# A change to a kernel

A Trainium2 kernel in raw Bass. Each change is traced through the code before it is run; then its result is given, and at the end why.

## The inputs

From the reference program:

~~~python
D_MODEL = 1024
BATCH = 1
SEQ = 256
DEPTH = 2
GRID_W = 64
CTX_LEN = 256
N_MIXERS = 2
N_HEADS = 16
N_KV_HEADS = 4
HEAD_DIM = D_MODEL // N_HEADS
GROUP = N_HEADS // N_KV_HEADS
Q_DIM = N_HEADS * HEAD_DIM
KV_DIM = N_KV_HEADS * HEAD_DIM
WINDOW = 128
BLOCK = 128
ROPE_THETA = 10000.0
ROPE_QUARTER = HEAD_DIM // 4
CONV_WIDTH = 3
D_FF = 2816
N_MOD = 9
RMS_EPS = 1e-6
NEG_INF = -1e30
HALF_STEP = 0.5
DEPTH_2 = 1
HEAD_DIM_2 = 64
ROPE_DIM = HEAD_DIM_2 // 4
ROPE_THETA_2 = 500000.0
NORM_EPS = 1e-6
ATTN_SCALE = HEAD_DIM_2 ** -0.5
NSA_HEADS = 8
NSA_GROUPS = 2
NSA_REP = NSA_HEADS // NSA_GROUPS
CMP_LEN = 32
CMP_STRIDE = 16
CMP_HIDDEN = 256
SEL_BLOCK = 64
SEL_TOPN = 8
WINDOW_2 = 512
WIN_QBLOCK = 128
NSA_QCHUNK = 64
MOBA_HEADS = 8
MOBA_BLOCK = 256
MOBA_TOPK = 3
MOBA_QCHUNK = 16
PAD_MULT = 256
D_FF_2 = ((-(-8 * D_MODEL // 3)) + 255) // 256 * 256
PLE_DIM = 256
IN_COLS = sum(IN_SPLITS)
IN_CUTS = tuple(int(c) for c in np.cumsum(IN_SPLITS)[:-1])
def setup_inputs(seed=0):
    out = dict(first_inputs(seed))
    for name, value in second_inputs(seed + 1).items():
        if name != "x":
            out[name + "_2"] = value
    return out
def setup_inputs(seed=0):
    import zlib
    import numpy as np
    out = dict(_drawn_inputs(seed))
    spreads = {}
    factors = {'attn_sink': 8.0,
     'nsa_q_gain_2': 7.18,
     'nsa_kc_gain_2': 8.0,
     'nsa_ks_gain_2': 8.0,
     'nsa_kw_gain_2': 8.0,
     'nsa_pe_k_2': 8.0,
     'nsa_pe_v_2': 3.951,
     'moba_q_gain_2': 7.178,
     'moba_k_gain_2': 8.0,
     'g_ple_2': 3.98}
    for name, (base, spread) in spreads.items():
        noise = np.random.default_rng([zlib.crc32(name.encode()), seed]).standard_normal(out[name].shape)
        drawn = base * np.exp(spread * noise) if base else spread * noise
        out[name] = __import__('jax').numpy.asarray(drawn.astype(out[name].dtype))
    for name, factor in factors.items():
        out[name] = (out[name] * factor).astype(out[name].dtype)
    return out
~~~

## The kernel

This version passes the check below. Parts that the changes do not touch are left out, as marked.

~~~python
from collections import namedtuple
from contextlib import ExitStack
import concourse.bass as bass
from concourse import mybir
F32 = mybir.dt.float32
F32R = mybir.dt.float32r
I32 = mybir.dt.int32
ALU = mybir.AluOpType
ACT = mybir.ActivationFunctionType
P = 128
D = 1024
NC = D // P
S = 256
T2 = 2 * S
D_FF = 2816
FFN_HALVES = (10, 12)
HID = max(FFN_HALVES)
assert sum(FFN_HALVES) * P == D_FF
N_MOD = 9
# ... lines 20 to 26 left out
PI_SAFE = 3.1415925
PARTS = ((0, 0), (0, 1), (1, 0))
N_FIRST = 2 * NC
N_MODS = 2 * N_MOD * NC
NT = 14
# ... lines 32 to 38 stand in the diff
    def phase(name, ul, elems, src=None, at=0, cols=COLS[X]):
        first[name] = len(units)
        for n in ul:
            units.append(Unit(name, n, src or name, at + n, elems, cols))
    def ffn(f, gu, dn):
        n0, n1 = FFN_HALVES
        if f < 3:
            k = APART[f]
            phase(f"gu{f}ax", range(k), UNIT, gu)
            phase(f"gu{f}az", range(k), UNIT, gu, cols=COLS[Z])
            phase(f"gu{f}a", range(k, n0), UNIT, gu, cols=BOTH)
            phase(f"dn{f}a", range(NC), n0 * P, dn + "a", cols=BOTH)
            phase(f"gu{f}b", range(n1), UNIT, gu, n0, BOTH)
            phase(f"dn{f}bx", range(NC), n1 * P, dn + "b")
            phase(f"dn{f}bz", range(NC), n1 * P, dn + "b", cols=COLS[Z])
        else:
            phase(f"gu{f}a", range(n0), UNIT, gu)
            phase(f"dn{f}a", range(NC), n0 * P, dn + "a")
            phase(f"gu{f}b", range(n1), UNIT, gu, n0)
            phase(f"dn{f}b", range(NC), n1 * P, dn + "b")
# ... lines 59 to 66 left out
    phase("attn_kvx", range(2), UNIT, "attn_kv")
    phase("attn_q", range(NC // 2), UNIT)
    phase("attn_kvz", range(2), UNIT, "attn_kv", cols=COLS[Z])
    phase("attn_o", range(NC // 2), UNIT)
    ffn(3, "gu11", "dn11")
    phase("w_in_a", range(8), UNIT)
    phase("w_in_b", range(2), UNIT)
    phase("w_in_c", range(2), UNIT)
    phase("w_in_d", range(8), UNIT)
    phase("w_up", range(4), UNIT)
    phase("w_out", range(4), UNIT)
    ffn(4, "gu2", "dn2")
    phase("ple_gate", range(4), UNIT)
    phase("ple_proj", range(1), UNIT)
    return units, first
UNITS, FIRST = weight_units()
COUNT = {name: sum(u.phase == name for u in UNITS) for name in FIRST}
def phase_units(*names):
    return [u for name in names for u in range(FIRST[name], FIRST[name] + COUNT[name])]
def numbered(units, start=0):
# ... lines 87 to 93 stand in the diff
assert made == N_MODS
def mods_by(u):
    return sum(len(g) for v, g in MOD_OF.items() if v < u)
GU = [f"gu{f}{h}" for f in range(5) for h in "ab"] + [f"gu{f}a{s}" for f in range(3) for s in "xz"]
GATED = numbered(sorted(phase_units("conv_cux", "conv_cuz", *GU)))
HALVED = numbered(sorted(phase_units("conv_b", *GU)))
CONV = numbered(phase_units("conv_cux", "conv_cuz"))
def halves_by(tile, *names):
    return max(HALVED[u] + 1 for u in phase_units(*[n for n in names if n in FIRST]) if UNITS[u].ul == tile)
def sum_out(o):
    return 2 * o + 1
def sum_in(i):
    return 2 * i if i < 7 else i + 6
def build(nc, t, out, vec_at):
    pe, dve, act, sp, pool = nc.tensor, nc.vector, nc.scalar, nc.sync, nc.gpsimd
# ... lines 109 to 111 left out
    def sem(name):
        return nc.alloc_semaphore(name)
# ... lines 114 to 126 left out
    tok = sb("tok", [P, 9])
    stats = sb("stats", [P, 5, 64])
    y = sb("y", [P, NC, T2])
    mod_raw = [sb(f"mod_raw{j}", [P, D]) for j in range(2)]
    mod_sb = sb("mod_sb", [P, N_MODS, 2])
    cond = sb("cond", [P, NC, 2])
    ab = sb("ab", [P, 2, NC, 2])
    ps_g = mem.enter_context(nc.psum_tensor("ps_g", [P, 4, 512], F32))
    ps_s = mem.enter_context(nc.psum_tensor("ps_s", [P, 4, 512], F32))
# ... lines 136 to 139 left out
    h1 = [sb(f"h{j}", [P, NC, T2], F32R, b1) for j in range(2)]
    wide = sb("wide", [P, 2, 2, S + 2], F32, b1)
    cond_b = sb("cond_b", [P, 2, D], F32, b1)
    early1 = ExitStack()
    w_scale = [y[:].rearrange("p a (b n) -> p (a b) n", n=P).rearrange("p (m k) n -> p m k n", m=4),
               sb("w_scale", [P, 4, NC, P], F32, early1)[:]]
    w_shift = sb("w_shift", [P, NC, D], F32, early1)
# ... lines 147 to 153 left out
    hid1 = [sb(f"hid{j}", [P, HID, T2], F32R, b1) for j in range(2)]
# ... lines 155 to 177 left out
    b_mod = vecs[:, vec_at["b_mod"]:vec_at["b_mod"] + 2 * N_MODS].rearrange("p (m s) -> p m s", s=2)
    dump = ps_s[:, 2:4, :].rearrange("p a n -> p (a n)")
# ... lines 180 to 198 left out
    def mod_at(layer, k):
        a = (layer * N_MOD + k) * NC
        return mod_sb[:, a:a + NC, :]
    def g_at(layer, n):
        a = vec_at["norm_g"] + (layer * 6 + n) * 2 * NC
        return vecs[:, a:a + 2 * NC].rearrange("p (c s) -> p c s", s=2)
    def compress_w(kv, jp):
        if kv == 1:
            return yt[:, jp, :]
        if jp < 8:
            return x[:, jp, S:T2]
        return mod_raw[(jp - 8) // 4][:, S * (jp % 4):S * (jp % 4) + S]
    IN = [(0, 0, 0), (0, 3, 2), (0, 6, 4), (1, 0, 0), (1, 3, 2), (1, 6, 4)]
    IN2 = {6: "g_mix", 7: "g_ffn", 8: "g_ple"}
    OUT = [(0, 2, 1, 0.5), (0, 5, 3, 1.0), (0, 8, 5, 0.5), (1, 2, 1, 0.5), (1, 5, 3, 1.0), (1, 8, 5, 0.5)]
    def stream_of(u):
        return Z if UNITS[u].cols == COLS[Z] else X
    def slot(p, s):
        return pair_slots[p % 2][:, :, COLS[s]]
# ... lines 218 to 224 stand in the diff
        "outz": ("v01", "23", "Vab", "cd", ""),
        "kvq": ("v", "01", "23", "V", "ab", "cd", ""),
    }
    Item = namedtuple("Item", "q k n mask sink neg_sink weight v tile half qt first last open close")
    items1, items2 = [], []
    for tile in range(NC):
        for half in range(2):
            head = (tile // 4) * 8 + half * 4 + tile % 4
            kvh = head // 4
            for qt in range(2):
                rws = slice(half * HD, (half + 1) * HD)
                items1.append(Item(
                    q1[rws, tile, qt * P:(qt + 1) * P], k1[rws, kvh // 2, :], T2, band[:, qt, :],
# ... lines 238 to 240 left out
    for tile in range(4):
        for half in range(2):
            head = half * 4 + tile
            rws = slice(half * HD, (half + 1) * HD)
            for qt in range(2):
# ... lines 246 to 251 left out
                for b, (kt_, vc_) in enumerate(((12, 0), (13, P))):
# ... lines 253 to 255 left out
    for j in range(4):
        for half in range(2):
            rws = slice(half * HD, (half + 1) * HD)
# ... lines 259 to 268 left out
            closed.append(n)
            n += it.close
        return Attention(items, hid, b, kept, closed)
    att1 = attention_plan(items1, hid1, 0, 0)
# ... lines 273 to 279 stand in the diff
    cond_in = sem("cond_in")
    scale_in = [sem(f"scale_in{j}") for j in range(2)]
    shift_in = [sem(f"shift_in{j}") for j in range(NC)]
    raw_in = [sem(f"raw_in{j}") for j in range(2)]
    mod_in = [sem(f"mod_in{j}") for j in range(2)]
    hi_made, lo_made = sem("hi_made"), sem("lo_made")
# ... lines 286 to 292 stand in the diff
        [sem(f"{n}_{s}") for s in "xz"]
        for n in ("sq_made", "sq_added", "sums_done", "var_made", "std_made", "rstd_made", "spread"))
    ab_made = sem("ab_made")
    n_mult, n_shift, n_high, n_low, o_scaled, o_mult, o_added = (
        [sem(f"{n}_{s}") for s in "xz"]
        for n in ("n_mult", "n_shift", "n_high", "n_low", "o_scaled", "o_mult", "o_added"))
    conv_mid = sem("conv_mid")
    conv_step = sem("conv_step")
    pads_made = sem("pads_made")
    rot_turned, rot_made, rot_step = sem("rot_turned"), sem("rot_made"), sem("rot_step")
    neg_made = sem("neg_made")
    i_scores, i_top, i_max, i_exp, i_total, i_sum, i_normed, i_turned, i_copied, i_out, i_half, i_kept, i_sink = (
        sem(n) for n in ("i_scores", "i_top", "i_max", "i_exp", "i_total", "i_sum", "i_normed", "i_turned", "i_copied",
                         "i_out", "i_half", "i_kept", "i_sink"))
    gn_hi, gn_lo = sem("gn_hi"), sem("gn_lo")
    flat_made = sem("flat_made")
    angle_step, sines_made = sem("angle_step"), sem("sines_made")
    br_logits, br_sig, br_turned, br_copied, br_made = (
        sem(n) for n in ("br_logits", "br_sig", "br_turned", "br_copied", "br_made"))
    r_square, r_summed, r_var, r_std, r_rows, r_spread, r_normed = (
        sem(n) for n in ("r_square", "r_summed", "r_var", "r_std", "r_rows", "r_spread", "r_normed"))
    r_swapped, r_cos, r_sin, r_rotated = (sem(n) for n in ("r_swapped", "r_cos", "r_sin", "r_rotated"))
    c_first, c_hidden, c_turned, c_hid_c, c_second = (
        sem(n) for n in ("c_first", "c_hidden", "c_turned", "c_hid_c", "c_second"))
    kc_copied, vc_copied, kc_squared, kc_summed, kc_var, kc_std, kc_step, kc_swapped, kc_made = (
        sem(n) for n in ("kc_copied", "vc_copied", "kc_squared", "kc_summed", "kc_var", "kc_std", "kc_step",
                         "kc_swapped", "kc_made"))
    merge_a, merge_sum, merge_hi, merge_lo = (sem(n) for n in ("merge_a", "merge_sum", "merge_hi", "merge_lo"))
    p_hi, p_lo = sem("p_hi"), sem("p_lo")
    pair_done, pair_mult, pair_added = sem("pair_done"), sem("pair_mult"), sem("pair_added")
    def sync_program():
        for dst, src in ((vecs[:], t["vecs"]), (mats[:], t["mats"]), (swap2[:], t["swap2"])):
            sp.dma_start(dst, src).then_inc(consts_in, 16)
        sp.dma_start(cond_b[:], t["cond"].partition_broadcast(P)).then_inc(cond_in, 16)
# ... lines 327 to 342 stand in the diff
                sp.dma_start(mod_raw[g % 2][:], t["w_mod"][g]).then_inc(mod_in[g % 2], 16)
        for pair in range(NC // 2):
            two = slice(2 * pair, 2 * pair + 2)
            sp.wait_ge(pair_added, pair + 1)
            sp.dma_start(out[:, two, :], x[:, two, 0:S]).then_inc(stored, 16)
# ... lines 348 to 354 stand in the diff
                for k in range(NC):
                    mm = pe.matmul(ps_g[0:2, n, :], cond[:, k, :], w_scale[n][:, :, k, :],
                                   start=(k == 0), stop=(k == NC - 1))
                mm.then_inc(by_pe, 1)
                pe.wait_ge(copied_by_pe, n + 1)
                for m in range(4):
# ... lines 361 to 367 stand in the diff
                    mm = pe.matmul(ps_s[:, s, S + j:S + j + 1], pair_of(ssum, s)[:, a, j * P:(j + 1) * P],
                                   ones[:, 0:1], start=(a == 0), stop=(a == 1))
            mm.then_inc(sums_done[s], 1)
        def spread_out(r, s):
            pe.wait_ge(rstd_made[s], r + 1)
            for j in range(2):
                mm = pe.matmul(ps_s[:, s, j * P:(j + 1) * P],
                               tok[:, 4 * s + 2 + j:4 * s + 3 + j].to_broadcast([P, P]), ident, start=True, stop=True)
            mm.then_inc(spread[s], 1)
        def rstd(r, s):
            sums(r, s)
            spread_out(r, s)
        def normed(i, s):
            return lambda k: pe.wait_ge(n_low[s], 4 * i + k // 2 + 1)
        def feature_unit(u, acts, kc, mt, ready=None, beside=None):
            w = [w_[u % 2][:, 0:kc * mt * P].rearrange("p (k n) -> p k n", k=kc) for w_ in (w_hi, w_lo)]
            cs = UNITS[u].cols
# ... lines 385 to 398 left out
        def token_unit(u, acts, beside=None):
# ... lines 400 to 402 left out
            for i in range(UNITS[u].cols.start // P, UNITS[u].cols.stop // P):
                for k in range(NC):
                    if beside is not None:
                        beside(i * NC + k)
                    for n, (wp, ap) in enumerate(PARTS):
                        mm = pe.matmul(ps_g[:, 2 * (u % 2) + i // 2, S * (i % 2):S * (i % 2) + S],
# ... lines 409 to 411 left out
        def feature_phase(name, acts, kc, mt, ready=None, beside=None):
            for n, u in enumerate(phase_units(name)):
                feature_unit(u, acts, kc, mt, ready if n == 0 else None,
                             None if beside is None else lambda at, n=n: beside(n, at))
        def norms_at(s, o, sums_o, spread_o, i, sums_i, spread_i):
            def beside(n, at):
                if (n, at) == sums_o:
                    sums(sum_out(o), s)
                if (n, at) == spread_o:
                    spread_out(sum_out(o), s)
                if (n, at) == sums_i:
                    sums(sum_in(i), s)
                if (n, at) == spread_i:
                    spread_out(sum_in(i), s)
            return beside
# ... lines 427 to 433 stand in the diff
                              norms_at(Z, i - 1, (0, 12), (1, 0), i, (4, 6), (4, 14)))
                feature_phase(f"gu{f}az", h, NC, 2, normed(i, Z))
            feature_phase(f"gu{f}a", h, NC, 2, normed(i, X) if f >= 3 else None)
            feature_phase(f"dn{f}a", hid, n0, 1, lambda k: pe.wait_ge(
                half_lo, halves_by(k, f"gu{f}a", f"gu{f}ax", f"gu{f}az")))
            feature_phase(f"gu{f}b", h, NC, 2)
            by_tile = lambda k: pe.wait_ge(half_lo, halves_by(k, f"gu{f}b"))
            if f < 3:
                o = (0, 2, 3)[f]
                feature_phase(f"dn{f}bx", hid, n1, 1, by_tile)
                feature_phase(f"dn{f}bz", hid, n1, 1, None,
                              norms_at(X, o, (1, 1), (1, 9), o + 1, (4, 11), (5, 3)))
            else:
                feature_phase(f"dn{f}b", hid, n1, 1, by_tile)
        def conv():
            feature_phase("conv_cux", h1, NC, 2, normed(1, X), norms_at(Z, 0, (0, 12), (1, 0), 1, (4, 10), (5, 1)))
            feature_phase("conv_cuz", h1, NC, 2, normed(1, Z))
            feature_phase("conv_b", h1, NC, 2)
            b = HALVED[FIRST["conv_b"]]
            feature_phase("conv_outx", hid1, NC, 2, lambda k: pe.wait_ge(half_lo, b + k // 2 + 1))
# ... lines 454 to 461 left out
        def attention(a):
            N = len(a.items)
            def scores(i):
# ... lines 465 to 467 left out
                pe.matmul(ps_g[:, i % 3, 0:it.n], it.q, it.k, start=True, stop=True).then_inc(i_scores, 1)
# ... lines 469 to 478 left out
            def outputs(i):
# ... lines 480 to 482 left out
                if it.open and a.closed[i] >= 2:
                    pe.wait_ge(i_kept, a.kept + a.closed[i] - 1)
# ... lines 485 to 497 left out
            pe.wait_ge(i_kept, a.kept + a.items[-1].tile + 1)
# ... lines 499 to 622 left out
        def up_phase():
            for u in phase_units("w_up"):
# ... lines 625 to 627 left out
                for m in range(2):
                    for src in range(2):
                        for k in range(4):
                            for n, (wp, ap) in enumerate(PARTS):
                                mm = pe.matmul(ps_g[:, 2 * (u % 2) + m, src * S:(src + 1) * S],
# ... lines 633 to 635 left out
        def ple():
            feature_phase("ple_gate", h2, NC, 2, normed(8, X))
            u = FIRST["ple_proj"]
# ... lines 639 to 641 left out
            pe.wait_ge(lo_made, 2 * u + 2)
            for pair in range(NC // 2):
                for m in (2 * pair, 2 * pair + 1):
                    for k in range(2):
                        for n, (wp, ap) in enumerate(PARTS):
# ... lines 647 to 657 stand in the diff
        ffn(2, 3, h1, hid1)
        attn_layer()
        rstd(sum_out(4), X)
        rstd(sum_in(5), X)
        ffn(3, 5, h1, hid1)
        rstd(sum_out(5), X)
        rstd(sum_in(6), X)
# ... lines 665 to 668 left out
        attention(att2)
        up_phase()
        feature_phase("w_out", h2, NC, 2, lambda k: pe.wait_ge(merge_lo, k // 2 + 1))
        rstd(sum_in(7), X)
        ffn(4, 7, h2, hid2)
# ... lines 674 to 699 stand in the diff
                cols = slice(n * half, (n + 1) * half)
                dve.wait_ge(hi_made, 2 * u + n + 1)
                dve.tensor_tensor(w_lo[u % 2][:, cols], w_raw[u % 2][:, cols], w_hi[u % 2][:, cols].bitcast(F32),
                                  ALU.subtract).then_inc(lo_made, 1)
# ... lines 704 to 710 stand in the diff
            dve.tensor_scalar(var, ps_s[:, s, S:S + 2], 1.0 / D, EPS, ALU.mult, ALU.add).then_inc(var_made[s], 1)
            dve.wait_ge(std_made[s], r + 1)
            dve.reciprocal(rstd, var).then_inc(rstd_made[s], 1)
        def spread_of(s):
            return ps_s[:, s:s + 1, 0:S].to_broadcast([P, 2, S])
        def mods_there(layer, k):
            needed = 2 * ((layer * N_MOD + k + 1) * NC - N_FIRST)
            if needed > 0:
                dve.wait_ge(mod_step, needed)
        def root_out(o, s):
            if s == X:
                layer, k, n, weight = OUT[o]
                mods_there(layer, k)
# ... lines 724 to 731 stand in the diff
                                         ALU.add, ALU.mult).then_inc(ab_made, 1)
            root(sum_in(i), s)
        def out_pairs(o, s, pairs):
            for p in pairs:
# ... lines 736 to 738 left out
                dve.tensor_tensor(slot(p, s), slot(p, s), spread_of(s), ALU.mult).then_inc(o_mult[s], 1)
# ... lines 740 to 743 left out
        def in_mult(i, s, p):
            if p == 0:
                dve.wait_ge(spread[s], sum_in(i) + 1)
            if p >= 2:
                dve.wait_ge(n_low[s], 4 * i + p - 1)
            if i < 6:
                dve.tensor_tensor(slot(p, s), x[:, 2 * p:2 * p + 2, COLS[s]], spread_of(s),
                                  ALU.mult).then_inc(n_mult[s], 1)
# ... lines 752 to 767 left out
        def beside(code, o, i, s, h):
            if "v" in code:
                root_out(o, s)
            out_pairs(o, s, [int(c) for c in code if c.isdigit()])
            if "V" in code:
                root_in(i, s)
            for p in range(4):
                if "abcd"[p] in code:
                    in_pair(i, s, h, p)
# ... lines 777 to 781 left out
        def turn_of(u, hid=None, keep_off=False):
# ... lines 783 to 786 left out
            if ph[:2] == "gu":
# ... lines 788 to 790 left out
                dve.tensor_tensor(prod[:, j, cs], gate_tmp[:, j, cs], ps_g[:, 2 * j + 1, cs],
                                  ALU.mult).then_inc(evac, 1)
            elif ph[:7] == "conv_cu":
# ... lines 794 to 796 left out
                dve.tensor_tensor(wide[:, j, s, 1:S + 1], gate_tmp[:, j, cs], ps_g[:, 2 * j + 1, cs],
                                  ALU.mult).then_inc(evac, 1)
            elif ph == "conv_b":
                dve.wait_ge(unit_done, u + 1)
                dve.wait_ge(half_lo, HALVED[u])
                dve.tensor_tensor(prod[:], y[:, 2 * ul:2 * ul + 2, :], ps_g[:, 2 * j:2 * j + 2, :],
                                  ALU.mult).then_inc(evac, 1)
            elif ph == "dn4a" or ph[:2] == "dn" and ph[3] == "b":
                d = x[:, ul, cs] if ph[2] == "4" else y[:, ul, cs]
                dve.wait_ge(unit_done, u + 1)
                if ph == "dn4b":
                    dve.wait_ge(evac, FIRST["dn4a"] + ul + 1)
                dve.tensor_tensor(d, d, ps_g[:, 2 * j, cs], ALU.add).then_inc(evac, 1)
            elif ph == "w_out":
                d = x[:, 2 * ul:2 * ul + 2, 0:S]
                dve.wait_ge(unit_done, u + 1)
                dve.tensor_tensor(d, d, ps_g[:, 2 * j:2 * j + 2, 0:S], ALU.add).then_inc(evac, 1)
# ... lines 814 to 819 left out
            elif ph[:7] == "conv_cu":
                for n, tap in enumerate((0, 2)):
# ... lines 822 to 825 left out
                    dve.scalar_tensor_tensor(y[:, ul, cs], wide[:, j, s, tap:tap + S], vec("conv_w", tap * NC + ul),
                                             y[:, ul, cs], ALU.mult, ALU.add).then_inc(conv_step, 1)
# ... lines 828 to 836 left out
        def window(us, codes, o, i, s, hid=None):
            beside(codes[0], o, i, s, h1)
            for u, code in zip(us, codes[1:], strict=True):
                turn_of(u, hid)
                beside(code, o, i, s, h1)
        def rotate1(rr, src, dst):
# ... lines 843 to 847 left out
            dve.tensor_tensor(dst, src, cos, ALU.mult).then_inc(rot_step, 1)
            dve.tensor_tensor(m1, ps_s[:, 2, :].rearrange("p (a n) -> p a n", a=2), sin,
                              ALU.mult).then_inc(rot_step, 1)
            dve.wait_ge(rot_step, 2 * rr + 2)
            dve.tensor_tensor(dst, dst, m1, ALU.add).then_inc(rot_made, 1)
        def attention(a):
# ... lines 854 to 889 left out
            def keep_low(i):
                it = a.items[i]
                if it.close:
                    n = a.closed[i]
                    dve.wait_ge(i_half, a.kept + n + 1)
                    dve.tensor_tensor(a.hid[1][:, it.tile, 0:S], ps_s[:, n % 2, 0:S],
                                      a.hid[0][:, it.tile, 0:S].bitcast(F32), ALU.subtract).then_inc(i_kept, 1)
# ... lines 897 to 907 left out
        def attn_layer():
# ... lines 909 to 925 left out
            dve.tensor_copy(k1[:, :, S:T2], k_raw[:, :, S:T2]).then_inc(rot_made, 1)
            dve.tensor_scalar(vec("neg_sink", 0, 16), vec("sink", 0, 16), -1.0, None, ALU.mult).then_inc(neg_made, 1)
# ... lines 928 to 960 left out
        def normalise_rows(pairs):
            for n, pair in enumerate(pairs):
                dve.wait_ge(r_spread, pair + 1)
                for j in (2 * pair, 2 * pair + 1):
                    dve.scalar_tensor_tensor(qk[:, j, :], qk[:, j, :], vec("qk_gain", j),
                                             ps_s[:, BANKS[n], S * (j % 2):S * (j % 2) + S],
                                             ALU.mult, ALU.mult).then_inc(r_normed, 1)
        def rotate2(pairs, n0):
            for n, pair in enumerate(pairs):
# ... lines 970 to 972 left out
                dve.tensor_tensor(ring[pair % 4].rearrange("p (a n) -> p a n", a=2),
                                  ps_s[:, BANKS[n0 + n], :].rearrange("p (a n) -> p a n", a=2),
                                  rope2[:, 1:2, :].to_broadcast([P, 2, S]), ALU.mult).then_inc(r_sin, 1)
# ... lines 976 to 981 left out
        def projections():
            turns(phase_units("w_in_a", "w_in_b"))
            dve.wait_ge(loads2_in, 16 * 11)
            dve.wait_ge(evac, FIRST["w_in_c"])
# ... lines 986 to 1000 left out
            dve.tensor_scalar(comp[:, 0, :, 0], comp[:, 0, :, 0], vec("any_block"), None,
                              ALU.mult).then_inc(br_made, 1)
            dve.wait_ge(r_summed, 2)
            dve.tensor_scalar(rows[:], ps_s[0:2 * NT, 0, 0:S], 1.0 / HD, EPS, ALU.mult, ALU.add).then_inc(r_var, 1)
# ... lines 1005 to 1019 left out
            dve.tensor_scalar(kc_tmp, ps_s[:, 1, KC], 1.0 / HD, EPS, ALU.mult, ALU.add).then_inc(kc_var, 1)
# ... lines 1021 to 1023 left out
            dve.scalar_tensor_tensor(kc, kc, vec("kc_gain"), kc_tmp, ALU.mult, ALU.mult).then_inc(kc_step, 1)
# ... lines 1025 to 1028 left out
            dve.tensor_tensor(kc_tmp, ps_s[:, 1, KC], rope2[:, 1, ends], ALU.mult).then_inc(kc_step, 1)
            dve.tensor_tensor(kc, kc, rope2[:, 0, ends], ALU.mult).then_inc(kc_step, 1)
            dve.wait_ge(kc_step, 4)
            dve.tensor_tensor(kc, kc, kc_tmp, ALU.add).then_inc(kc_made, 1)
        def up_phase():
            for u in phase_units("w_up"):
# ... lines 1035 to 1039 left out
                dve.tensor_tensor(pa, gates[:, 2 * ul:2 * ul + 2, :], ps_g[:, 2 * j:2 * j + 2, 0:S],
                                  ALU.mult).then_inc(merge_a, 1)
                dve.tensor_tensor(pb, gates[:, 2 * ul + NC:2 * ul + NC + 2, :], ps_g[:, 2 * j:2 * j + 2, S:T2],
                                  ALU.mult).then_inc(evac, 1)
# ... lines 1044 to 1048 left out
                low_split(u + 2)
# ... lines 1050 to 1052 left out
        def ple():
# ... lines 1054 to 1057 left out
            dve.wait_ge(evac, FIRST["ple_proj"])
            for pair in range(NC // 2):
                two = slice(2 * pair, 2 * pair + 2)
                dve.wait_ge(pair_done, pair + 1)
                dve.tensor_tensor(yt[:, two, :], gates[:, two, :], ps_g[:, pair, :].rearrange("p (b n) -> p b n", b=2),
                                  ALU.mult).then_inc(pair_mult, 1)
                dve.wait_ge(pair_mult, pair + 1)
                dve.tensor_tensor(x[:, two, 0:S], x[:, two, 0:S], yt[:, two, :], ALU.add).then_inc(pair_added, 1)
        def last_of(name):
            return phase_units(name)[-1]
# ... lines 1068 to 1083 stand in the diff
        window(phase_units("conv_cux"), BESIDE["cux"], 0, 1, Z)
        turns(phase_units("conv_cuz"))
        dve.wait_ge(conv_step, 2 * len(CONV))
        turns(phase_units("conv_b"), hid1)
        turns(phase_units("conv_outx"))
        window(phase_units("conv_outz"), BESIDE["outz"], 1, 2, X)
        window(phase_units("gu1ax"), BESIDE["gux"], 1, 2, Z, hid1)
        ffn_units(1, hid1)
        window(phase_units("dn1bz"), BESIDE["dnz"], 2, 3, X)
        window(phase_units("gu2ax"), BESIDE["gux"], 2, 3, Z, hid1)
        ffn_units(2, hid1)
        window(phase_units("dn2bz"), BESIDE["dnz"], 3, 4, X)
        attn_layer()
        between(4, 5, h1)
        low_split(last_of("attn_o") + 2)
        ffn_units(3, hid1, last_off=True)
        between(5, 6, h2)
        low_split(last_of("dn3b") + 2)
# ... lines 1102 to 1105 left out
        dve.wait_ge(evac, FIRST["gu4a"])
# ... lines 1107 to 1109 left out
        dve.wait_ge(evac, FIRST["ple_gate"])
# ... lines 1111 to 1113 left out
    def scalar_program():
        def high_split(u):
            half = UNITS[u].elems // 2
            act.wait_ge(raw_in[u % 2], 16 * (u // 2 + 1))
            if u >= 2:
                act.wait_ge(unit_done, u - 1)
            for n in range(2):
                cols = slice(n * half, (n + 1) * half)
                act.activation(w_hi[u % 2][:, cols], w_raw[u % 2][:, cols], ACT.Copy).then_inc(hi_made, 1)
        def squares(r, s, p, src):
            if p == 0 and r:
                act.wait_ge(sums_done[s], r)
            if p >= 2:
                act.wait_ge(sq_added[s], 3 * r + p - 1)
            act.activation(pair_of(ssum if p == 0 else sq, s), src[:, 2 * p:2 * p + 2, COLS[s]],
                           ACT.Square).then_inc(sq_made[s], 1)
        def first_mods():
            act.wait_ge(consts_in, 48)
            act.activation(cond[:], vec("cond", 0, 2 * NC).rearrange("p (k s) -> p k s", s=2),
# ... lines 1133 to 1149 stand in the diff
            act.activation(var, var, ACT.Sqrt).then_inc(std_made[s], 1)
        def sqrt_ready():
            act.activation(tok[:, 8:9], tok[:, 8:9], ACT.Sqrt)
        def scaled(o, s, p):
            if p >= 2:
                act.wait_ge(o_added[s], 4 * o + p - 1)
            for a in range(2):
                ins = act.activation(slot(p, s)[:, a, :], y[:, 2 * p + a, COLS[s]], ACT.Copy,
                                     scale=ab[:, 1, 2 * p + a, s:s + 1])
            ins.then_inc(o_scaled[s], 1)
        def root_out(o, s):
            act.wait_ge(ab_made, 2 * o + 2)
            scaled(o, s, 0)
            scaled(o, s, 1)
            root(sum_out(o), s)
        def given_back(o, s, p):
            act.wait_ge(o_added[s], 4 * o + p + 1)
            squares(sum_out(o) + 1, s, p, x)
            if p < 2:
# ... lines 1169 to 1174 stand in the diff
                for a in range(2):
                    c = 2 * p + a
                    ins = act.activation(slot(p, s)[:, a, :], slot(p, s)[:, a, :], ACT.Identity,
                                         bias=mod_at(layer, k)[:, c, s:s + 1], scale=ab[:, 0, c, s:s + 1])
                ins.then_inc(n_shift[s], 1)
                act.wait_ge(n_shift[s], 4 * i + p + 1)
            act.activation(h[0][:, 2 * p:2 * p + 2, COLS[s]], slot(p, s), ACT.Copy).then_inc(n_high[s], 1)
        def beside(code, o, i, s, h):
            if "v" in code:
                root_out(o, s)
            for c in code:
                if c.isdigit():
                    given_back(o, s, int(c))
            if "V" in code:
                root(sum_in(i), s)
            for p in range(4):
                if "abcd"[p] in code:
                    taken_in(i, s, h, p)
        def between(o, i, h):
            sqrt_ready()
# ... lines 1195 to 1198 left out
        def turn_of(u, hid=None, keep_off=False):
# ... lines 1200 to 1209 left out
            elif ph[:2] == "dn" and ph[3] == "a" and ph != "dn4a":
                act.wait_ge(unit_done, u + 1)
                act.activation(y[:, ul, cs], ps_g[:, 2 * j, cs], ACT.Copy).then_inc(evac, 1)
# ... lines 1213 to 1216 left out
            elif ph[:7] == "attn_kv":
                act.wait_ge(unit_done, u + 1)
                if ul == 0:
                    act.activation(k_raw[:, :, cs], ps_g[:, 2 * j:2 * j + 2, cs], ACT.Copy).then_inc(evac, 1)
# ... lines 1221 to 1261 left out
        def window(us, codes, o, i, s, hid=None):
            if "v" in codes[0]:
                sqrt_ready()
            beside(codes[0], o, i, s, h1)
            for u, code in zip(us, codes[1:], strict=True):
                turn_of(u, hid)
                beside(code, o, i, s, h1)
        def attention(a):
# ... lines 1270 to 1293 left out
            for s in range(N + 6):
                if s < N:
                    exponent(s)
                if 0 <= s - 3 < N:
                    copy_turned(s - 3)
# ... lines 1299 to 1305 stand in the diff
            turns(phase_units("attn_kvz"))
            attention(att1)
            act.wait_ge(i_kept, NC)
            turns(phase_units("attn_o"), last_off=True)
        def second_loads():
            loads = [
                (x[:, :, S:T2], t["cw1"][0].rearrange("p (k n) -> p k n", k=8)),
                (mod_raw[0][:], t["cw1"][1][:, 0:1024]),
                (mod_raw[1][:], t["cw1"][1][:, 1024:2048]),
# ... lines 1315 to 1331 left out
        def projections():
            turns(phase_units("w_in_a", "w_in_b"))
            act.wait_ge(loads2_in, 16 * 11)
            act.wait_ge(evac, FIRST["w_in_c"])
# ... lines 1336 to 1363 left out
            turn_of(d[6])
# ... lines 1365 to 1371 left out
            turn_of(d[7])
        def up_phase():
            for u in phase_units("w_up"):
                ul = UNITS[u].ul
                high_split(u + 2)
                act.wait_ge(merge_sum, ul + 1)
                act.activation(h2[0][:, 2 * ul:2 * ul + 2, :], merged, ACT.Copy).then_inc(merge_hi, 1)
        def last_of(name):
            return phase_units(name)[-1]
        def ffn_units(f, hid, last_off=False):
# ... lines 1382 to 1390 stand in the diff
        window(phase_units("conv_cux"), BESIDE["cux"], 0, 1, Z)
        turns(phase_units("conv_cuz"))
        turns(phase_units("conv_b"), hid1)
        turns(phase_units("conv_outx"))
        window(phase_units("conv_outz"), BESIDE["outz"], 1, 2, X)
        window(phase_units("gu1ax"), BESIDE["gux"], 1, 2, Z, hid1)
        ffn_units(1, hid1)
        window(phase_units("dn1bz"), BESIDE["dnz"], 2, 3, X)
        window(phase_units("gu2ax"), BESIDE["gux"], 2, 3, Z, hid1)
        ffn_units(2, hid1)
        window(phase_units("dn2bz"), BESIDE["dnz"], 3, 4, X)
        attn_layer()
        between(4, 5, h1)
        high_split(last_of("attn_o") + 2)
        ffn_units(3, hid1, last_off=True)
        sqrt_ready()
        beside("v0123", 5, 6, X, h2)
        second_loads()
        sqrt_ready()
        beside("Vabcd", 5, 6, X, h2)
# ... lines 1411 to 1422 left out
    def pool_program():
# ... lines 1424 to 1433 left out
        def window(codes, o, s, per_pair):
            for n, code in enumerate(codes):
                if per_pair and n and n % per_pair == 0:
                    add(sum_out(o), Z, n // per_pair - 1)
                for c in code:
                    if c.isdigit():
                        add(sum_out(o) + 1, s, int(c))
        def cosines(pairs):
            for pair in pairs:
                two = qk[:, 2 * pair:2 * pair + 2, :]
                pool.wait_ge(r_swapped, pair + 1)
                pool.tensor_tensor(two, two, rope2[:, 0:1, :].to_broadcast([P, 2, S]), ALU.mult).then_inc(r_cos, 1)
# ... lines 1446 to 1480 left out
def layout(i):
# ... lines 1482 to 1525 left out
    tok = np.arange(S)
# ... lines 1527 to 1595 left out
~~~

## The check

Each version is built for the chip and then run in the instruction-level simulator with its race detector on. The run must end, and the outputs must be finite and agree with the reference within bounds. A version can fail by a data race, a semaphore race, a deadlock, NaN or inf, wrong values, a read of memory that it has not written, or a refusal by the build. The simulator fills memory that was never written with NaN and refuses most reads of bytes that still belong to an earlier tile.

## Change 1, to the kernel above

~~~diff
--- before.py
+++ after.py
@@ -32,7 +32,7 @@
 X, Z = 0, 1
 COLS = (slice(0, S), slice(S, T2))
 BOTH = slice(0, T2)
-APART = (4, 7, 7)
+APART = (6, 7, 7)
 Unit = namedtuple("Unit", "phase ul src at elems cols")
 def weight_units():
     units, first = [], {}
@@ -87,7 +87,7 @@
     return {u: start + n for n, u in enumerate(units)}
 MOD_OF, made = {}, N_FIRST
 for name, n in (("gu0a", 2), ("dn0a", 1), ("gu0b", 2), ("conv_b", 2), ("gu1a", 2), ("dn1a", 1), ("gu1b", 2),
-                ("gu2a", 2), ("dn2a", 1), ("gu2b", 2)):
+                ("gu2a", 2), ("dn2a", 1), ("gu2b", 2), ("gu3b", 1)):
     for u in phase_units(name):
         MOD_OF[u] = range(made, min(made + n, N_MODS))
         made = MOD_OF[u].stop
@@ -218,7 +218,7 @@
     def pair_of(a, s):
         return a[:, s, :].rearrange("p (a n) -> p a n", a=2)
     BESIDE = {
-        "first": ("", "a", "bc", "d", ""),
+        "first": ("", "", "V", "", "ab", "cd", ""),
         "dnz": ("", "v", "01", "23", "V", "a", "b", "cd", ""),
         "gux": ("v", "0", "12", "3", "V", "ab", "cd", ""),
         "cux": ("v", "0", "1", "23", "V", "ab", "cd", "", ""),
@@ -273,7 +273,7 @@
     att2 = attention_plan(items2, hid2, len(items1), NC)
     turned = [ps_g[:, 3, :], ps_s[:, 2, :], ps_s[:, 3, :]]
     consts_in = sem("consts_in")
-    x_in = sem("x_in")
+    x_in, ctx_in = sem("x_in"), sem("ctx_in")
     band_in, rope1_in = sem("band_in"), sem("rope1_in")
     loads2_in = sem("loads2_in")
     stored = sem("stored")
@@ -286,7 +286,7 @@
     unit_done, evac = sem("unit_done"), sem("evac")
     gate_made, half_hi, half_lo = sem("gate_made"), sem("half_hi"), sem("half_lo")
     cond_made = sem("cond_made")
-    mod_step, first_mod = sem("mod_step"), sem("first_mod")
+    mod_step, first_mod = sem("mod_step"), [sem(f"first_mod_{s}") for s in "xz"]
     by_pe, copied_by_pe, first_turned = sem("by_pe"), sem("copied_by_pe"), sem("first_turned")
     first_kept = sem("first_kept")
     sq_made, sq_added, sums_done, var_made, std_made, rstd_made, spread = (
@@ -327,16 +327,22 @@
         def shifts(a, b):
             for g in range(a, b):
                 sp.dma_start(w_shift[:, g, :], t["w_mod"][g]).then_inc(shift_in[g], 16)
-        sp.dma_start(w_scale[0], t["w_scale"][0]).then_inc(scale_in[0], 16)
-        sp.dma_start(x[:, :, 0:S], t["x"]).then_inc(x_in, 16)
-        shifts(0, 4)
-        sp.dma_start(x[:, :, S:T2], t["ctx"]).then_inc(x_in, 16)
-        sp.dma_start(w_scale[1], t["w_scale"][1]).then_inc(scale_in[1], 16)
-        shifts(4, NC)
-        for u, unit in enumerate(UNITS):
+        def weights(u):
+            unit = UNITS[u]
             if u >= 2:
                 sp.wait_ge(lo_made, 2 * (u - 2) + 2)
             sp.dma_start(w_raw[u % 2][:, 0:unit.elems], t[unit.src][unit.at]).then_inc(raw_in[u % 2], 16)
+        sp.dma_start(x[:, :, 0:S], t["x"]).then_inc(x_in, 16)
+        sp.dma_start(w_scale[0], t["w_scale"][0]).then_inc(scale_in[0], 16)
+        shifts(0, 4)
+        sp.dma_start(w_scale[1], t["w_scale"][1]).then_inc(scale_in[1], 16)
+        weights(0)
+        shifts(4, NC)
+        sp.dma_start(x[:, :, S:T2], t["ctx"]).then_inc(ctx_in, 16)
+        for u in range(1, len(UNITS)):
+            weights(u)
+            if u - 3 in MOD_OF and UNITS[u - 3].phase == "gu3b":
+                sp.wait_ge(i_kept, NC)
             for g in MOD_OF.get(u - 3, ()):
                 if g >= N_FIRST + 2:
                     sp.wait_ge(mod_step, 2 * (g - N_FIRST - 1))
@@ -348,7 +354,6 @@
         sp.wait_ge(stored, 16 * (NC // 2))
     def tensor_program():
         def first_mods():
-            pe.wait_ge(consts_in, 48)
             pe.wait_ge(cond_made, 1)
             for n in range(2):
                 pe.wait_ge(scale_in[n], 16)
@@ -361,7 +366,11 @@
                     mm = pe.transpose(ps_g[:, 2 + n, 2 * m:2 * m + 2], ring[n][0:2, m * P:(m + 1) * P],
                                       ident[0:2, 0:2])
                 mm.then_inc(first_turned, 1)
+                if n == 0:
+                    spread_out(sum_in(0), X)
         def sums(r, s):
+            if r == 0:
+                pe.wait_ge(consts_in, 48)
             pe.wait_ge(sq_added[s], 3 * (r + 1))
             for j in range(2):
                 for a in range(2):
@@ -427,7 +436,8 @@
         def ffn(f, i, h, hid):
             n0, n1 = FFN_HALVES
             if f == 0:
-                feature_phase("gu0ax", h, NC, 2, normed(i, X))
+                feature_phase("gu0ax", h, NC, 2, normed(i, X),
+                              norms_at(Z, -1, None, None, 0, (2, 6), (3, 6)))
                 feature_phase("gu0az", h, NC, 2, normed(i, Z))
             elif f < 3:
                 feature_phase(f"gu{f}ax", h, NC, 2, normed(i, X),
@@ -647,11 +657,8 @@
                             mm = pe.matmul(ps_g[:, pair, S * (m % 2):S * (m % 2) + S], w[wp][:, k, m * P:(m + 1) * P],
                                            hid2[ap][:, k, :], start=(k == 0 and n == 0), stop=(k == 1 and n == 2))
                 mm.then_inc(pair_done, 1)
+        sums(sum_in(0), X)
         first_mods()
-        sums(sum_in(0), X)
-        sums(sum_in(0), Z)
-        spread_out(sum_in(0), X)
-        spread_out(sum_in(0), Z)
         ffn(0, 0, h1, hid1)
         conv()
         ffn(1, 2, h1, hid1)
@@ -674,26 +681,33 @@
         rstd(sum_in(8), X)
         ple()
     def vector_program():
-        def products(w, g, done, before):
-            for s in range(2):
-                if s == 0 and before:
-                    dve.wait_ge(done, before - 1)
-                dve.tensor_tensor_reduce(dump if s == 0 else w, w, cond_b[:, s, :], 1.0, b_mod[:, g, s:s + 1],
-                                         ALU.mult, ALU.add, mod_sb[:, g, s:s + 1]).then_inc(done, 1)
+        def product(w, g, s, into):
+            return dve.tensor_tensor_reduce(into, w, cond_b[:, s, :], 1.0, b_mod[:, g, s:s + 1],
+                                            ALU.mult, ALU.add, mod_sb[:, g, s:s + 1])
+        def first_products(tiles, s):
+            for g in tiles:
+                if s == X:
+                    dve.wait_ge(shift_in[g], 16)
+                    if g:
+                        dve.wait_ge(first_mod[X], g)
+                product(w_shift[:, g, :], g, s, dump if s == X else w_shift[:, g, :]).then_inc(first_mod[s], 1)
+        def first_scales(n):
+            tiles = slice(NC + 4 * n, NC + 4 * n + 4)
+            dve.wait_ge(first_turned, n + 1)
+            dve.tensor_tensor(mod_sb[:, tiles, :], ps_g[:, 2 + n, 0:8].rearrange("p (m s) -> p m s", s=2),
+                              b_mod[:, tiles, :], ALU.add).then_inc(first_kept, 1)
         def first_mods():
-            dve.memset(tok[:], 1.0).then_inc(first_kept, 1)
+            dve.memset(tok[:, 8:9], 1.0).then_inc(first_kept, 1)
             dve.wait_ge(consts_in, 48)
+            root(sum_in(0), X)
             dve.wait_ge(cond_made, 2)
-            for n in range(2):
-                for g in range(4 * n, 4 * n + 4):
-                    dve.wait_ge(shift_in[g], 16)
-                    products(w_shift[:, g, :], g, first_mod, 2 * g)
-                tiles = slice(NC + 4 * n, NC + 4 * n + 4)
-                dve.wait_ge(first_turned, n + 1)
-                dve.tensor_tensor(mod_sb[:, tiles, :], ps_g[:, 2 + n, 0:8].rearrange("p (m s) -> p m s", s=2),
-                                  b_mod[:, tiles, :], ALU.add).then_inc(first_kept, 1)
+            first_products(range(4), X)
+            first_scales(0)
+            low_split(0)
+            first_products(range(4, NC), X)
+            first_scales(1)
             dve.wait_ge(first_kept, 3)
-            dve.wait_ge(first_mod, 2 * NC)
+            first_scale_of_norm()
         def low_split(u):
             half = UNITS[u].elems // 2
             for n in range(2):
@@ -704,7 +718,11 @@
         def mod_products(g):
             n = g - N_FIRST
             dve.wait_ge(mod_in[g % 2], 16 * (n // 2 + 1))
-            products(mod_raw[g % 2][:], g, mod_step, 2 * n)
+            w = mod_raw[g % 2][:]
+            if n:
+                dve.wait_ge(mod_step, 2 * n - 1)
+            product(w, g, X, dump).then_inc(mod_step, 1)
+            product(w, g, Z, w).then_inc(mod_step, 1)
         def root(r, s):
             var, rstd = tok[:, 4 * s:4 * s + 2], tok[:, 4 * s + 2:4 * s + 4]
             dve.wait_ge(sums_done[s], r + 1)
@@ -724,8 +742,12 @@
                 dve.scalar_tensor_tensor(ab[:, 1], mod_at(layer, k), weight, g_at(layer, n),
                                          ALU.mult, ALU.mult).then_inc(ab_made, 1)
             root(sum_out(o), s)
+        def first_scale_of_norm():
+            layer, k, n = IN[0]
+            dve.scalar_tensor_tensor(ab[:, 0], mod_at(layer, k + 1), 1.0, g_at(layer, n),
+                                     ALU.add, ALU.mult).then_inc(ab_made, 1)
         def root_in(i, s):
-            if s == X and i < 6:
+            if s == X and 0 < i < 6:
                 layer, k, n = IN[i]
                 mods_there(layer, k + 1)
                 dve.scalar_tensor_tensor(ab[:, 0], mod_at(layer, k + 1), 1.0, g_at(layer, n),
@@ -1068,16 +1090,21 @@
         def ffn_units(f, hid, last_off=False):
             turns(phase_units(*[n for n in (f"gu{f}az", f"gu{f}a", f"dn{f}a", f"gu{f}b", f"dn{f}bx", f"dn{f}b")
                                 if n in FIRST]), hid, last_off)
-        first_mods()
         dve.memset(wide[:, :, :, 0:1], 0.0).then_inc(pads_made, 1)
         dve.memset(wide[:, :, :, S + 1:S + 2], 0.0).then_inc(pads_made, 1)
-        dve.wait_ge(x_in, 32)
-        root_in(0, X)
-        root_in(0, Z)
-        low_split(0)
+        dve.wait_ge(x_in, 16)
+        first_mods()
         beside("abcd", None, 0, X, h1)
         low_split(1)
-        window(phase_units("gu0ax"), BESIDE["first"], None, 0, Z, hid1)
+        dve.wait_ge(ctx_in, 16)
+        first_products((2, 3), Z)
+        dve.wait_ge(first_mod[Z], 2)
+        for n, u in enumerate(phase_units("gu0ax")):
+            turn_of(u, hid1)
+            beside(BESIDE["first"][n + 1], None, 0, Z, h1)
+            if n < 3:
+                first_products(((4, 5), (6, 7), (0, 1))[n], Z)
+                dve.wait_ge(first_mod[Z], 2 * n + 4)
         ffn_units(0, hid1)
         window(phase_units("dn0bz"), BESIDE["dnz"], 0, 1, X)
         dve.wait_ge(pads_made, 2)
@@ -1133,17 +1160,17 @@
                            ACT.Silu).then_inc(cond_made, 1)
             act.wait_ge(cond_in, 16)
             act.activation(cond_b[:], cond_b[:], ACT.Silu).then_inc(cond_made, 1)
+            act.wait_ge(x_in, 16)
+            for p in range(4):
+                squares(sum_in(0), X, p, x)
+            act.wait_ge(first_kept, 1)
+            sqrt_ready()
+            root(sum_in(0), X)
             for n in range(2):
                 act.wait_ge(by_pe, n + 1)
                 act.activation(ring[n][0:2, :], ps_g[0:2, n, :], ACT.Copy).then_inc(copied_by_pe, 1)
                 if n == 0:
-                    act.wait_ge(x_in, 32)
-                    for s in (X, Z):
-                        for p in range(4):
-                            squares(sum_in(0), s, p, x)
-            high_split(0)
-            high_split(1)
-            act.wait_ge(first_kept, 1)
+                    high_split(0)
         def root(r, s):
             var = tok[:, 4 * s:4 * s + 2]
             act.wait_ge(var_made[s], r + 1)
@@ -1169,6 +1196,8 @@
                 scaled(o, s, p + 2)
         def taken_in(i, s, h, p):
             act.wait_ge(n_mult[s], 4 * i + p + 1)
+            if i == 0:
+                act.wait_ge(first_mod[s], NC)
             if i < 6:
                 layer, k, n = IN[i]
                 act.wait_ge(ab_made, 2 * i + 1)
@@ -1299,7 +1328,7 @@
                 if 0 <= s - 6 < N:
                     keep_high(s - 6)
         def attn_layer():
-            act.wait_ge(mod_step, 2 * (N_MODS - N_FIRST))
+            act.wait_ge(mod_step, 2 * mods_by(FIRST["attn_kvx"]))
             act.dma_start(band, t["band"]).then_inc(band_in, 16)
             act.dma_start(rope1, t["rope1"]).then_inc(rope1_in, 16)
             window(phase_units("attn_kvx", "attn_q"), BESIDE["kvq"], 3, 4, Z)
@@ -1382,9 +1411,11 @@
             turns(phase_units(*[n for n in (f"gu{f}az", f"gu{f}a", f"dn{f}a", f"gu{f}b", f"dn{f}bx", f"dn{f}b")
                                 if n in FIRST]), hid, last_off)
         first_mods()
-        root(sum_in(0), X)
-        root(sum_in(0), Z)
         beside("abcd", None, 0, X, h1)
+        high_split(1)
+        act.wait_ge(ctx_in, 16)
+        for p in range(4):
+            squares(sum_in(0), Z, p, x)
         window(phase_units("gu0ax"), BESIDE["first"], None, 0, Z, hid1)
         ffn_units(0, hid1)
         window(phase_units("dn0bz"), BESIDE["dnz"], 0, 1, X)
~~~

### Trace

1. Hunks in order.
 - `APART` first entry 4→6: gu0ax and gu0az get 6 units each, gu0a 4.
 - `MOD_OF` gains ("gu3b", 1): the last modulation tiles move there.
 - `BESIDE["first"]` has seven codes.
 - `x_in` splits off `ctx_in`; `first_mod` becomes a pair.
 - Sync: load order changes, `weights(u)`, and a wait `i_kept >= NC` before the gu3b tiles.
 - PE: `consts_in` wait moves into `sums`; X sums precede `first_mods`, X spread sits inside it, Z sums and spread go beside gu0ax.
 - DVE: products split by stream; `tok` memset shrinks to column 8; `first_scale_of_norm` added; start order changes.
 - ACT: squares X, sqrt, root X inside `first_mods`; Z squares after `high_split(1)`; `taken_in` waits on `first_mod`; `attn_layer` wait shrinks.

2. Modulation counts. N_MODS = 2·9·8 = 144, N_FIRST = 16, so 128 tiles. Units: gu0a now 4 units ×2 = 8 (formerly 6 ×2 = 12); dn0a 8; gu0b 12×2 = 24; conv_b: presumably 4 units×2 = 8; gu1a 3×2 = 6; dn1a 8; gu1b 24; gu2a 6; dn2a 8; gu2b 24. Sum 8+8+24+8+6+8+24+6+8+24 = 124. Previously 128, so `assert made == N_MODS` held without slack. Now 4 remain, and gu3b (12 units, 1 each) takes 4, then empty ranges. `range(made, min(made+1,144))` gives range(144,144), stop 144; made stays 144. The assertion holds.

3. Which tiles are late? Tiles 140..143: layer 1, k=8 is (9+8)·8 = 136..143. That is OUT[5], the scale for o=5, used by `root_out(5, X)` after ffn 3, where `mods_there(1, 8)` waits 2·(18·8−16) = 256. Produced during gu3b, before. Good. The DVE runs `mod_products` in `turns` for MOD_OF units; that body is in left-out lines. Empty ranges for later gu3b units do no harm in either loop shown.

4. Does the later mod_raw load collide? `mod_raw` is 2×[P,1024], used by attention as `compress_w` for second-layer loads (`second_loads`, after ffn 3). In `second_loads`, ACT writes mod_raw[0]; it comes after `beside("v0123",5,...)`, where `ab_made` implies mod_step 256. The tile products have read by then. Between, `attn_layer` may load `band` and `rope1` into places; the ACT wait there used to be mod_step ≥ 256, and now 2·mods_by(attn_kvx) = 2·124 = 248. So band/rope1 lie on mod_raw (or similar), and the new sync wait `i_kept >= NC` holds the gu3b loads until attention 1 has kept all 8 tiles. i_kept reaches 8 after all items of att1 (kept=0; one increment per closed n; ACT itself waits `i_kept, NC` at the end of attention). All rope and band reads precede that for the DVE queue. The wait sits at u−3 in gu3b for every unit; cheap, no value change.

5. Does the sync wait deadlock? It is at u with UNITS[u−3].phase gu3b, after weights(u); attention precedes in PE order and needs weights only earlier. PE's attn_o and gu3 follow. No cycle. The next `sp.wait_ge(mod_step, 2*(g-17))` for g=140 is 246 ≤ 248. Good. mods_by counts v < FIRST["attn_kvx"] : conv_b, gu0..gu2 and dn0a..dn2a, 124. Good.

6. Sync start: x, w_scale[0], shifts(0,4), w_scale[1], weights(0), shifts(4,8), ctx, weights(1). `w_scale[0]` is a view of `y`; fine, y is written later in dn0a. w_raw slots: `weights(0)` and `weights(1)` have no waits; u=2 waits lo_made ≥ 2. Does w_raw alias early1 memory (w_shift)? hid1 is allocated after `early1`, possibly overlapping w_shift or w_scale[1]; left-out lines decide. If w_shift aliases hid1, the last access to each w_shift tile must precede the hid writes on its bytes. In the old code all products preceded the Z root and the whole of gu0ax. Now `first_products(...,Z)` writes and reads w_shift after turn_of(gu0ax units). That is the riskiest spot.

7. Follow it. `early1` holds w_scale[1] (4·8·128·4 = 16 KiB) then w_shift (8·1024·4 = 32 KiB). Then probably early1 closes and hid1 (2 × 12·512·4 = 24 KiB each) takes the same bytes. hid0 covers bytes 0..24K: w_scale[1] (0–16K) and w_shift g=0,1 (16–24K). hid1 covers 24–48K: g=2..7. The pool is a stack, so hid1 on this region exactly: 48 KiB total = 16+32. Lines 147-153 may put something between, but the order of Z products (2,3), (4,5), (6,7), (0,1) fits this: tile t of hid[1] at 24K+2K·t, g=2 at 24K..28K, g=3 28..32K: tiles 0,1 and 2,3 of hid[1]. gu0ax unit u writes hid tile u (X columns). Unit 0 low writes 24K..25K: g=2, done before. Unit 1: g=2; unit 2,3: g=3; unit 4,5: g=4; tiles 6,7: g=5. hid[0]: tile t at 2K·t: tiles 0..7 touch 0–16K, w_scale[1]; tiles 8,9: 16–20K, g=0. Unit n is followed by products (4,5) after 0, (6,7) after 1, (0,1) after 2. So all finish before unit 3 starts, under this layout.

8. Cross-engine orders: hid[0] writes by ACT (half_hi) for unit t into w_scale[1] bytes, after PE's read: PE's by_pe precedes PE unit work. hid[0] tile 8 comes in gu0a, much later. Z products are all DVE; hid[1] writes by DVE follow with `dve.wait_ge(first_mod[Z], 2n+4)`: after n=0, 4 ; n=1, 6; n=2, 8. Counts: (2,3) →2, (4,5)→4, (6,7)→6, (0,1)→8. Matches. The X products read tile g, and Z writes w in place: X ended because ACT order? DVE X product g=7 first_mod[X]=8; Z writes w_shift[g] read by X earlier: `first_products` X waits `first_mod[X] >= g`, so by g=7, 7 are complete; tile 2 is safe; tile 7 at Z after unit 1; the DVE in between waits n_high X events that follow `first_mod[X] >= NC` at ACT. Ordered transitively.

9. `product` X writes `dump` = ps_s[:,2:4]; banks 2,3, PE unused there then. X dump WAW waits g. Also Z does not touch dump. Pending Z accumulates mod_sb[:, g, 1]: disjoint columns.

10. ACT `taken_in(0,s)` waits first_mod[s] ≥ 8 and ab_made ≥ 1. For Z: taken_in at code "ab" after unit 3 (codes: index 1 "", 2 "V", 3 "", 4 "ab", 5 "cd", 6 ""). Seven codes, six units: zip strict length 6 = 6. DVE completes Z products by unit 2's end. `root(sum_in(0),Z)` at "V" after unit 1.

11. PE Z sums at (2,6): sums(0,Z) waits sq_added[Z] ≥3, needing ACT squares Z and pool adds, before ACT's window; pool may need order: pool_program lines left out, presumably adds (0,X) then (0,Z). Spread at (3,6) waits rstd_made[Z], which DVE makes after turn_of(unit 1). DVE root Z needs var: sums at unit 2 on PE, which needs ps_g slots: unit 2 on slot 0 waits evac of unit 0, done. ACT root at "V" after unit 1 too. No cycle. DVE then turns unit 2, which needs PE unit 2 after the sums. Spread in unit 3, slot 1, waits unit 1's evac. Good. in_pair after unit 3 needs spread. Good.

12. `norms_at(Z,-1,None,None,...)`: (n,at)==None false; sum_out not evaluated. Feature_unit calls beside with at: 16 values for kc 8, mt 2. Good.

13. gu0az waits normed(0,Z), n_low. DVE after unit 5 gives nothing more. Fine.

14. PE start: sums(0,X) waits consts and sq_added 3. ACT squares X come after both Silus and x_in, before copying by_pe; PE first_mods matmul comes after sums; no cycle. ps_s bank 0 sums; spread_out(0,X) in n==0 after first_turned(1): waits rstd_made[X], DVE root X comes right after consts, needing sums_done and std_made. ACT root X precedes its copies; needs var_made from DVE root. DVE root occurs first. ACT first: sqrt_ready waits first_kept 1. Good. DVE root waits std_made. No cycle.

15. `tok` memset only col 8; columns 0–7 are written by root before reads. sqrt_ready in place on tok[:,8]. Fine. first_kept count: 1+1+1=3 retained; `first_kept` waiters 1: could increments mix? memset precedes; first_scales(0) follows DVE root which follows ACT. Good.

16. low_split(0) on DVE sits between first_scales(0) and X products 4..7: waits hi_made 1, from ACT high_split(0) at n==0 after copying by_pe 1; needs raw_in unit 0. ACT then waits by_pe 2: PE needs w_scale[1], spread. Fine. low_split(1) follows beside; ACT high_split(1) after beside. sync: weights(1) at u=1, no waits. ACT beside needs first_mod[X] 8 and DVE n_mult. Good.

17. PSUM banks: DVE `dump` banks ps_s 2,3; first_scales read ps_g bank 2,3; PE gu0ax unit 0 starts ps_g 0,1 and unit 1 banks 2,3: unit 1 comes after unit 0, which waits h1 n_low, which follows ab_made after first_kept 3. Spread X writes ps_s bank 0 while DVE reads? DVE read var from ps_s bank 0 before rstd_made. Good. Z spread writes bank 1.

18. ab_made: one increment for i=0 from first_scale_of_norm; root_in(0,Z) skips (s≠X). `first_scale_of_norm` waits only first_kept ≥3, reading tiles 8..15 scales. mod k+1=1. Good. Race on `cond_in`/cond_made: unchanged. DVE waits cond_made 2 now after root; PE cond_made 1 fine. DVE loads x_in 16 no issue; ctx reads by DVE/ACT wait ctx_in. Pool adds read sq/ssum only. Pool adding lines may be unchanged.

19. Forecast. The riskiest access is the late Z product in w_shift beneath hid1; the `first_mod[Z]` waits and the tile order close it. The rest closes on counts. Left-out pool lines and the placement of hid1 remain unseen. A pass is the likelier result.

Verdict before the run: it passes the check (chance of passing: 75 in 100).

### Result

The version passed the check. It also gave the right result on a Trainium2 chip.

## Why change 1 passed

A near version deadlocked:

~~~text
DeadlockException: Deadlock detected!
simulate(): machine quiescent with 53 timeline(s) still parked — deadlock:
  core 0 I-17400: parked on SemWait { wait: SyncWait { sync_type: semaphore, id: 130, ant_name: Some("mod_step"), wait_mode: sem_ge_imm, wait_value: Some(96), wait_reg: None }, receive_overhead_ns: 7 }
  core 0 I-21648: parked on SemWait { wait: SyncWait { sync_type: semaphore, id: 143, ant_name: Some("var_made_x"), wait_mode: sem_ge_imm, wait_value: Some(5), wait_reg: None }, receive_overhead_ns: 8 }
[cut]
~~~

From that version to this one:

~~~diff
--- before.py
+++ after.py
@@ -33,5 +33,5 @@
 COLS = (slice(0, S), slice(S, T2))
 BOTH = slice(0, T2)
-APART = (7, 7, 7)
+APART = (6, 7, 7)
 Unit = namedtuple("Unit", "phase ul src at elems cols")
 def weight_units():
@@ -219,5 +219,5 @@
         return a[:, s, :].rearrange("p (a n) -> p a n", a=2)
     BESIDE = {
-        "first": ("", "", "V", "", "a", "b", "cd", ""),
+        "first": ("", "", "V", "", "ab", "cd", ""),
         "dnz": ("", "v", "01", "23", "V", "a", "b", "cd", ""),
         "gux": ("v", "0", "12", "3", "V", "ab", "cd", ""),
@@ -1329,5 +1329,5 @@
                     keep_high(s - 6)
         def attn_layer():
-            act.wait_ge(mod_step, 2 * (N_MODS - N_FIRST))
+            act.wait_ge(mod_step, 2 * mods_by(FIRST["attn_kvx"]))
             act.dma_start(band, t["band"]).then_inc(band_in, 16)
             act.dma_start(rope1, t["rope1"]).then_inc(rope1_in, 16)
~~~

The tightest place is `mods_there`, which makes Vector wait on tiles that its own queue produces. In `window(phase_units("conv_outz"), BESIDE["outz"], 1, 2, X)`, the code "Vab" calls `root_in(2, X)`. `IN[2]` is `(0, 6, 4)`, so `mods_there(0, 7)` needs 2·(8·8 − 16) = 96, or 48 tiles. With `APART = (6, 7, 7)`, gu0a has 4 units, and the tiles before outz are 8 + 8 + 24 + 8 = 48. That is exact, with no slack.

With `APART = (7, 7, 7)`, gu0a has 3 units and the sum is 46, so `mod_step` stops at 92. The missing tiles belong to gu1a, later in the same Vector queue. The message shows this: a wait on `mod_step` for 96, and one on `var_made_x` for 5, which is Scalar in `root(sum_in(2), X)` with r = 4. The first wait is likely I-17400 on Vector.

`act.wait_ge(mod_step, 2 * mods_by(FIRST["attn_kvx"]))` closes a second hang: it asks for 248. The near version's 256 would include gu3b tiles that come after attention (not run, as the first hang precedes it). The rule, that a queue cannot wait for its own later work, comes from the code.

The trace in hindsight. The forecast was right, though its reasons miss the tightest point. Step 2 counted the tiles per phase and step 5 the 248 before attention, but step 3 compared that supply with only one Vector need, the 256 of `root_out(5, X)`. The need of 96 at conv_outz, met exactly by 48 tiles, was not computed. Steps 4 and 5 did close the wait of 256 that would hang next.

Steps 4, 6 and 7 place band, rope1 and hid1 by guess; steps 8, 11 and 12 rest partly on left-out pair, Pool and `feature_unit` lines. The pass settles for the simulator the doubts of step 19 about the Pool lines and hid1.

To carry over. When work units are moved between phases that carry background products, add up the products finished before each consumer's wait and compare with every wait value in order, not only the total and the last one.
